# A change to a kernel

A Trainium2 kernel in raw Bass. Each change is traced through the code before it is run; then its result is given, and at the end why.

## The inputs

From the reference program:

~~~python
D_MODEL = 1024
BATCH = 1
SEQ = 256
DEPTH = 1
N_MEM = 256
SC_WIDTH = D_MODEL
SC_KERNEL = 3
CF_WIDTH = D_MODEL
CF_KERNEL = 31
XA_HEADS = 4
XA_HEAD_DIM = D_MODEL // XA_HEADS
PEER_HEADS = 8
PEER_NKEYS = 128
PEER_TOPK = 16
PEER_QDIM = 256
PEER_HALF = PEER_QDIM // 2
PEER_EXPERTS = PEER_NKEYS * PEER_NKEYS
PEER_CHUNK = 128
IN_COLS = 3 * SC_WIDTH + 2 * CF_WIDTH + 2 * D_MODEL
EPS = 1e-6
N_HEADS_A = 8
N_KV_A = 2
HEAD_DIM_A = 64
WINDOW = 128
BLOCK = 128
N_HEADS_B = 8
QK_NOPE = 64
QK_ROPE = 32
V_DIM_B = 64
Q_LORA = 256
KV_LORA = 128
ROPE_THETA = 10000.0
D_FF = 4 * D_MODEL
WIDTH_A = N_HEADS_A * HEAD_DIM_A
WIDTH_B = N_HEADS_B * V_DIM_B
KV_WIDTH_A = N_KV_A * HEAD_DIM_A
Q_HEAD_B = QK_NOPE + QK_ROPE
KV_HEAD_B = QK_NOPE + V_DIM_B
SPLITS = (D_MODEL, D_MODEL, WIDTH_A, KV_WIDTH_A, KV_WIDTH_A, Q_LORA, KV_LORA, QK_ROPE)
D_IN = int(sum(SPLITS))
SPLIT_IDX = tuple(int(i) for i in np.cumsum(SPLITS)[:-1])
_drawn_inputs = setup_inputs
def setup_inputs(seed=0):
    out = dict(first_inputs(seed))
    for name, value in second_inputs(seed + 1).items():
        if name != "x":
            out[name + "_2"] = value
    return out
def setup_inputs(seed=0):
    import zlib
    import numpy as np
    out = dict(_drawn_inputs(seed))
    spreads = {}
    factors = {'cf_b_pw1': 2.769,
     'cf_ln_g': 2.745,
     'cf_ln_b': 2.704,
     'norm_xa_g': 5.932,
     'norm_mem_g': 4.809,
     'q_a_norm_2': 7.439,
     'kv_a_norm_2': 4.657,
     'post_norm_mix_2': 3.743,
     'pre_norm_mlp_2': 12.825,
     'post_norm_mlp_2': 16.539,
     'sinks_2': 5.993}
    for name, (base, spread) in spreads.items():
        noise = np.random.default_rng([zlib.crc32(name.encode()), seed]).standard_normal(out[name].shape)
        drawn = base * np.exp(spread * noise) if base else spread * noise
        out[name] = __import__('jax').numpy.asarray(drawn.astype(out[name].dtype))
    for name, factor in factors.items():
        out[name] = (out[name] * factor).astype(out[name].dtype)
    return out
~~~

## The kernel

This version passes the check below. Parts that the changes do not touch are left out, as marked.

~~~python
from contextlib import ExitStack
import concourse.bass as bass
from concourse import mybir
F32, F32R, BF16 = mybir.dt.float32, mybir.dt.float32r, mybir.dt.bfloat16
I32, U32 = mybir.dt.int32, mybir.dt.uint32
ALU = mybir.AluOpType
ACT = mybir.ActivationFunctionType
AX = mybir.AxisListType.X
P = 128
SEQ = 256
D = 1024
DT = D // P
NC = SEQ // P
EPS = 1e-6
SCK, CFK = 3, 31
XH, XHD = 4, 256
PH, NKEYS, TOPK = 8, 128, 16
HA, HDA, KVA = 8, 64, 2
HB, NOPE, ROPE = 8, 64, 32
QHB, KVHB = NOPE + ROPE, 128
FF = 4096
RING, SLOT = 3, 2048
# ... lines 23 to 29 left out
FH = FF // P // 2
# ... lines 31 to 33 left out
C3 = TWO_PI - C1 - C2
PI_IN = 3.1415925
HALF_PI = 1.5707963267948966
ROUND = 12582912.0
LOWEST = -3.0e38
# ... lines 39 to 45 stand in the diff
    VEC_AT[_name] = NVEC
    NVEC += _n
CONSTS = [("ident", P), ("band", SEEN), ("causal", SEEN), ("rot", P), ("freq", 1), ("iota", TOPK)]
CONST_AT, NCONST = {}, 0
for _name, _n in CONSTS:
# ... lines 51 to 56 left out
def plan():
    p, split = [], {}
    def add(weight, blocks, name, per, engine, first=0):
        for n, b in enumerate(blocks):
            p.append((weight, b, [(name, first + n * per + j) for j in range(per)], engine))
    def other(name, n, engine, first=0):
        p.append((None, 0, [(name, first + i) for i in range(n)], engine))
# ... lines 64 to 97 left out
    for i in range(HA + HB + 3):
# ... lines 99 to 111 left out
        elif i in ROTATED:
            other("qrot", 2, "dve", ROTATED[i])
        for t in GATE_TILES.get(i, ()):
            if t % 2 == 0:
                split[gate_tile(t + 1)] = "w_in_2", t // 2
                p.append(("w_in_2", t // 2, [gate_tile(t)], "act"))
            else:
                p.append((None, 0, [gate_tile(t)], "act"))
# ... lines 120 to 128 stand in the diff
LOAD_AT = {key: i for i, key in enumerate(LOADS)}
TILES = [(name, i, engine) for _, _, tiles, engine in PLAN for name, i in tiles]
# ... lines 131 to 137 stand in the diff
    _seen[_e] += 1
    FREE_ORDER.append((_e, _seen[_e]))
BEFORE_GATHERS = LOAD_OF["pq", 15]
# ... lines 141 to 147 stand in the diff
SLOTS = 11
WHOLE_SLOT = dict(zip(WHOLE, [*range(SLOTS - 2), 2, 0, 1, 9, 10, 5]))
RA, RB, RC = ((BEFORE_GATHERS + n) % RING for n in (1, 2, 3))
QUERY_HOMES = [*(i % RING for i in QUERIES[:RING]), 3 * RING, 3 * RING + 1, RING + RB, 2 * RING + RB, RING + RC]
LATE_PLACES = [*QUERY_HOMES[:RING], RING + RA, 2 * RING + RA, 2 * RING + RC, *QUERY_HOMES[RING:]]
# ... lines 153 to 161 left out
for _i in range(len(LOADS)):
    HI_COUNT.append(_i + 1 - sum(_j <= _i for _j in (*PLAIN, *WHOLE)))
    RAW_COUNT.append(sum(_j % RING == _i % RING and _j not in WHOLE and _j not in QUERIES[RING:] for _j in range(_i + 1)))
    if _i in WHOLE or _i in PLAIN:
        LO_BY.append(None)
        continue
# ... lines 168 to 174 stand in the diff
NORMED = {}
_n = 0
for _name, _k in NORMS:
    if _name not in ("ln_mean", "xa", "mlp"):
        _n += _k
        NORMED[_name] = _n
# ... lines 181 to 196 stand in the diff
    _n += _k - 1
    SUM_ENDS[_name] = _n
def square_count(name, k):
    return sum(n for _, n in SQUARES[:ROOTS.index(name)]) + k + 1
def split_count(name, k):
    return SPLIT_ENDS[name] - SPLITS[name][0] + k + 1
UNITS = [("x", h) for h in range(XH)] + [("a", h) for h in range(HA)] + [("b", h) for h in range(HB)]
PV_TILES = {"a": "apv", "b": "bpv"}
U2 = NC * SEQ
def two_blocks(nc, T):
    ctx = ExitStack()
    with ctx:
        def sem(name):
            return ctx.enter_context(nc.semaphore(name))
        def sb(name, words, dt=F32):
            return ctx.enter_context(nc.sbuf_tensor(name, [P, words], dt))
        W = DT * SEQ
        CFW, CXW = CFK - 1 + SEQ, SCK - 1 + SEQ
# ... lines 215 to 217 left out
        x_res = sb("x_res", W)
        h_norm = sb("h_norm", W)
        squares = sb("squares", W)
        zeros = sb("zeros", P)
        mean_d = sb("mean_d", P)
        rstd = sb("rstd", SEQ)
# ... lines 224 to 226 left out
        eps = sb("eps", 1)
# ... lines 228 to 236 left out
        turns = sb("turns", SEQ)
        probs = sb("probs", 2 * U2)
        probs_t = squares[:, 0:2 * U2]
        pos_i = cos_t[:].bitcast(I32)
        row_max = sb("row_max", 2 * NC)
        neg_max = sb("neg_max", 2 * NC)
        row_sum = sb("row_sum", 2 * NC)
        sink_e = sb("sink_e", 2 * NC)
        row_all = sb("row_all", 2 * NC)
        row_inv = sb("row_inv", 2 * NC)
        def shared(*tensors):
            with ExitStack() as scope:
                return [scope.enter_context(nc.sbuf_tensor(name, [P, words], dt)) for name, words, dt in tensors]
# ... lines 250 to 264 left out
        x_hi = [sb("x_hi_a", W, F32R), x_hi_b]
        x_lo = [sb("x_lo_a", W, F32R), x_lo_b]
# ... lines 267 to 280 left out
        def x_piece(c, k):
            return x_res[:, k * SEQ + c * P:k * SEQ + (c + 1) * P]
# ... lines 283 to 293 left out
        (gate_a, gate_b, q_a, k_a, v_a, c_q, c_kv, k_r, q_b, k_b, v_b, o_a, alibi) = shared(
            ("gate_a", W, F32), ("gate_b", W, F32), ("q_a", 4 * SEQ, F32), ("k_a", KVA * SEQ, F32),
            ("v_a", NC * P, F32), ("c_q", 2 * SEQ, F32), ("c_kv", SEQ, F32), ("k_r", SEQ, F32),
            ("q_b", HB * SEQ, F32), ("k_b", HB * SEQ, F32), ("v_b", NC * D, F32), ("o_a", 4 * SEQ, F32),
            ("alibi", 2 * U2, F32))
        lora_squares, seen_t = h_norm[:, 0:2 * U2], h_norm[:, 2 * U2:]
        def seen(buf, u):
# ... lines 301 to 306 stand in the diff
        psum = [ctx.enter_context(nc.psum_tensor(f"bank{i}", [P, 512], F32)) for i in range(8)]
# ... lines 308 to 313 stand in the diff
        SHORT_ACC, RSTD_PS = psum[7][:, 0:SEQ], psum[7][:, SEQ:2 * SEQ]
        def v(name, i=0, n=1):
            at = VEC_AT[name] + i
            return vec[:, at:at + n]
        def k_of(name, lo=0, hi=None):
# ... lines 319 to 321 left out
        ident = k_of("ident")
        def ct(buf, i, width=SEQ):
            return buf[:, i * width:(i + 1) * width]
        def acc(name, i, width=SEQ):
            return ACC[TILE_AT[name, i] % 4][:, 0:width]
        raw_landed = [sem(f"raw_landed{i}") for i in range(RING)]
        whole_landed = [sem(f"whole_landed{i}") for i in range(SLOTS)]
        w_hi_ready = sem("w_hi_ready")
        w_lo_ready = {"dve": sem("w_lo_by_dve"), "pool": sem("w_lo_by_pool")}
# ... lines 331 to 336 stand in the diff
        x_landed = [sem(f"x_landed{i}") for i in range(2)]
        mem_landed = sem("mem_landed")
        pos_landed = sem("pos_landed")
        out_stored = sem("out_stored")
        filled = sem("filled")
        acc_ready = sem("acc_ready")
        acc_freed = {"act": sem("acc_freed_by_act"), "dve": sem("acc_freed_by_dve")}
# ... lines 344 to 346 left out
        rooted = sem("rooted")
# ... lines 348 to 355 left out
        residual_added = sem("residual_added")
# ... lines 357 to 396 left out
        def done(ins, s, n=1):
            ins.then_inc(s, n)
            key = id(s)
            counts[key] = counts.get(key, 0) + n
            return s, counts[key]
        def wait_drained(eng, name, i):
            engine, n = FREE_ORDER[TILE_AT[name, i]]
            eng.wait_ge(acc_freed[engine], n)
        def wait_tile(eng, name, i):
            eng.wait_ge(acc_ready, TILE_AT[name, i] + 1)
        def ring(buf, i):
# ... lines 408 to 414 stand in the diff
        def w_lo_split(eng, api, i):
            eng.wait_ge(w_hi_ready, HI_COUNT[i])
            wait_halves_free(eng, i)
            api.tensor_tensor(ring(w_lo, i), ring(raw, i), ring(w_hi, i).bitcast(F32),
                              ALU.subtract).then_inc(w_lo_ready[LO_BY[i][0]], 1)
# ... lines 420 to 429 left out
        def _(sp):
            for half in range(2):
                tiles = slice(half * DT // 2, (half + 1) * DT // 2)
                sp.dma_start(x_res[:].rearrange("p (t s) -> p t s", t=DT)[:, tiles],
                             T["x_t"].rearrange("(t p) s -> p t s", p=P)[:, tiles]).then_inc(x_landed[half], 16)
# ... lines 435 to 444 left out
            def load_whole(i):
                name, b = LOADS[i]
                n, at = i - WHOLE[0], WHOLE_SLOT[i]
                if WHOLE_USE[i] > 1:
                    sp.wait_ge(acc_ready, LAST_TILE[WHOLE[at]] + 1)
                else:
                    sp.wait_ge(rows_free, NC * PH * TOPK - TOPK + DIAGS + ROWS_EARLY + min(max(n + 1, RING), SLOTS - 2))
                sp.dma_start(whole(i), T[name][b]).then_inc(whole_landed[at], 16)
            sp.dma_start(vec[:], T["vecs"]).then_inc(vec_landed, 16)
            load(0)
            load(1)
            sp.dma_start(const[:], T["consts"]).then_inc(const_landed, 16)
            sp.dma_start(mem_raw.rearrange("p (t s) -> p t s", t=DT),
                         T["mem_t"].rearrange("(t p) s -> p t s", p=P)).then_inc(mem_landed, 16)
            sp.dma_start(pos_i, T["positions_2"].to_broadcast([P, SEQ])).then_inc(pos_landed, 16)
            sp.dma_start(pos_ci[:], T["positions_col"]).then_inc(pos_landed, 16)
            sp.dma_start(subkeys[:].rearrange("p (a n) -> p a n", a=2), T["subkeys_t"].rearrange("a c n -> c a n")).then_inc(subkeys_landed, 16)
            for i in range(2, QUERIES[RING]):
                load(i)
            for n in range(RING, PH):
                user = ("q", 7) if n < RING + 2 else ("xo", 3) if n < PH - 1 else ("xo", 5)
                sp.wait_ge(acc_ready, TILE_AT[user] + 1)
                sp.dma_start(query_weights(n), T["w_peer_q"][n]).then_inc(query_landed[n - RING], 16)
# ... lines 468 to 480 stand in the diff
            g.memset(mean_d[:], 1.0 / D).then_inc(filled, 1)
            g.memset(zeros[:], 0.0).then_inc(filled, 1)
            g.memset(cf_in[:].rearrange("p (t s) -> p t s", t=DT)[:, :, 0:CFK - 1], 0.0).then_inc(filled, 1)
            g.memset(cx_in[:].rearrange("p (t s) -> p t s", t=DT)[:, :, 0:SCK - 1], 0.0).then_inc(filled, 1)
            g.memset(eps_squared[:], EPS * EPS).then_inc(filled, 1)
            g.memset(eps[:], EPS).then_inc(filled, 1)
# ... lines 487 to 493 left out
            def gathers(head, stage_at, first=False):
# ... lines 495 to 497 left out
                for k in range(TOPK):
                    if first:
                        if k >= ROWS_EARLY and LATE_PLACES[k - ROWS_EARLY] in QUERY_HOMES:
                            n = QUERY_HOMES.index(LATE_PLACES[k - ROWS_EARLY])
                            pool.wait_ge(acc_ready, LAST_TILE[QUERIES[n]] + 1)
# ... lines 503 to 516 left out
            for u in range(XH, XH + HA):
                _, h = UNITS[u]
# ... lines 519 to 526 left out
        def _(pe):
            tile = [0]
            def open_tile(name, i):
                t = tile[0]
                assert TILE_AT[name, i] == t, (name, i, t)
                if t >= 4:
                    engine, n = FREE_ORDER[t - 4]
                    pe.wait_ge(acc_freed[engine], n)
                tile[0] += 1
                return ACC[t % 4]
            def slot(name, b):
                i = LOAD_AT[name, b]
                engine, n = LO_BY[i]
                pe.wait_ge(w_lo_ready[engine], n)
                return ring(w_hi, i), ring(w_lo, i)
# ... lines 542 to 545 left out
            def linear_whole(name, which, wname, b, cols, lo=0, rows=P):
                w = whole_slot(wname, b)
                for j, i in enumerate(which):
# ... lines 549 to 554 left out
                    mm.then_inc(acc_ready, 1)
            def linear_plain(name, which, i, norm_name):
                if i in QUERIES[RING:]:
                    n = QUERIES.index(i)
                    w = query_weights(n)
                    pe.wait_ge(query_landed[n - RING], 16)
                else:
                    w = ring(raw, i)
                    pe.wait_ge(raw_landed[i % RING], 16 * RAW_COUNT[i])
                outs = [open_tile(name, n) for n in which]
                for k in range(DT):
                    pe.wait_ge(normed, NORMED[norm_name] - DT + k + 1)
                    for j, out in enumerate(outs):
                        at = k * 256 + j * P
                        mm = nc.tensor.matmul(out[:, 0:SEQ], w[:, at:at + P], ct(h_norm, k),
                                              start=(k == 0), stop=(k == DT - 1))
                        if k == DT - 1:
                            mm.then_inc(acc_ready, 1)
# ... lines 573 to 579 stand in the diff
                nc.tensor.matmul(out, s_hi, m_lo, start=False, stop=False)
                return nc.tensor.matmul(out, s_lo, m_hi, start=False, stop=last)
            def linear(name, which, wname, b, x, kt, cols, lo=0, rows=P, first_k=0):
                w = slot(wname, b)
                for j, i in enumerate(which):
                    out = open_tile(name, i)
                    for k in range(kt):
                        at = k * cols + lo + j * P
                        mm = three(out[0:rows, 0:SEQ], [half[:, at:at + rows] for half in w],
                                   halves(x, first_k + k), k == 0, k == kt - 1)
                    mm.then_inc(acc_ready, 1)
            def linear_wide(name, which, wname, b, x, beside=lambda k: None):
                outs = []
                for j, i in enumerate(which):
                    w = slot(wname, b + j // 2)
                    outs.append((open_tile(name, i), w, j % 2 * P))
                for k in range(DT):
                    moving = halves(x, k)
                    for out, w, lo in outs:
                        at = k * 256 + lo
                        mm = three(out[:, 0:SEQ], [half[:, at:at + P] for half in w], moving, k == 0, k == DT - 1)
                        if k == DT - 1:
                            mm.then_inc(acc_ready, 1)
                    beside(k)
# ... lines 604 to 607 left out
            def stat_beside(name, k):
                if k == 0:
                    pe.wait_ge(rooted, ROOTS.index(name))
                pe.wait_ge(squared, square_count(name, k))
                mm = nc.tensor.matmul(STAT[:, 0:SEQ], mean_d[:], ct(squares, k), start=(k == 0), stop=(k == DT - 1))
                if k == DT - 1:
                    mm.then_inc(stat_ready, 1)
            def stat_sum(name):
                n = NORM_AT[name]
                if n and NORMS[n - 1][0] == "ln_mean":
                    pe.wait_ge(centred, DT)
                elif n:
                    pe.wait_ge(rooted, ROOTS.index(NORMS[n - 1][0]) + 1)
                tiles = [0, *range(SUMMED[name], DT)]
                for k in tiles:
                    if k:
                        pe.wait_ge(squared, square_count(name, k))
                    else:
                        pe.wait_ge(summed, SUM_ENDS[name])
                    if name in BY_TOKEN:
                        for c in range(NC):
                            mm = nc.tensor.matmul(STAT[:, c:c + 1], ct(squares, k)[:, c * P:(c + 1) * P], mean_d[:, 0:1],
                                                  start=(k == c == 0), stop=(k == tiles[-1] and c == NC - 1))
                    else:
                        mm = nc.tensor.matmul(STAT[:, 0:SEQ], mean_d[:], ct(squares, k), start=(k == 0), stop=(k == tiles[-1]))
                mm.then_inc(stat_ready, 1)
            def spread(name):
                pe.wait_ge(inverted, BY_TOKEN.index(name) + 1)
                for c in range(NC):
                    nc.tensor.matmul(RSTD_HALVES[c], rstd_col[:, c:c + 1].to_broadcast([P, P]), ident,
                                     start=True, stop=True).then_inc(rstd_spread, 1)
# ... lines 639 to 668 left out
            def scores(u):
                kind, h = UNITS[u]
# ... lines 671 to 689 left out
            def sum_values(u):
                kind, h = UNITS[u]
# ... lines 692 to 694 left out
                if kind == "a":
                    r = slice(HDA * (h % 2), HDA * (h % 2) + HDA)
                    values, row, at, width = v_a, P, (h // 4) * HDA, HDA
                else:
                    r = slice(NOPE * (h % 2), NOPE * (h % 2) + NOPE)
                    values, row, at, width = v_b, D, h * KVHB + NOPE, NOPE
# ... lines 701 to 890 left out
            for i in range(HA + HB + 3):
                u = XH + i
                if i < HA + HB:
# ... lines 894 to 899 left out
                    elif i >= HA:
                        if i == HA:
                            pe.wait_ge(rope_ready, 2 + HB)
# ... lines 903 to 908 left out
                beside_attention(i)
            for name, wname in (("oa", "w_o_a_2"), ("ob", "w_o_b_2")):
                for b in range(2):
                    linear(name, range(4 * b, 4 * b + 4), wname, b, name, 4, 512)
# ... lines 913 to 930 stand in the diff
            s = nc.scalar
            def square(name, ready, src):
                for k in range(dict(NORMS)[name]):
                    square_tile(name, k, ready, src)
            def square_tile(name, k, ready, src):
                if k == 0 and ROOTS.index(name):
                    act.wait_ge(stat_ready, NORM_AT[ROOTS[ROOTS.index(name) - 1]] + 1)
                ready(k)
                s.activation(ct(squares, k), ct(src, k), ACT.Square).then_inc(squared, 1)
            def split_hi(x, k, ready, src, **scale):
                _, pair, first, reader = SPLITS[x]
                if reader is not None and k == 0:
                    act.wait_ge(acc_ready, TILE_AT[reader] + 1)
                ready(k)
                s.activation(ct(x_hi[pair], first + k), src, ACT.Copy, **scale).then_inc(x_hi_ready, 1)
# ... lines 946 to 949 left out
            def ahead(name, i):
                if (name, i) in LOAD_OF:
                    at = LOAD_OF[name, i]
                    if at not in WHOLE:
                        round_to(min(at + LEAD, BEFORE_GATHERS) if at <= BEFORE_GATHERS else at + LEAD)
# ... lines 955 to 963 left out
            def normed_tile(norm_name):
                first = NORMED[norm_name] - dict(NORMS)[norm_name]
                return lambda k: act.wait_ge(normed, first + k + 1)
            def drained_tile(name, of=lambda k: k):
                return lambda k: wait_drained(act, name, of(k))
            def root(name):
                act.wait_ge(stat_ready, NORM_AT[name] + 1)
                n = ROOTS.index(name)
                if n:
                    if ROOTS[n - 1] in SCALED:
                        wait_drained(act, {"xa": "q", "mlp": "up"}[ROOTS[n - 1]], 0)
                    else:
                        act.wait_ge(normed, NORMED[ROOTS[n - 1]])
                out, n = (root_col, NC) if name in BY_TOKEN else (root_buf, SEQ)
                s.activation(out[:], STAT[:, 0:n], ACT.Sqrt, bias=eps[:, 0:1]).then_inc(rooted, 1)
            def drain(name, i, out, func=ACT.Copy, width=SEQ, bias=None, rows=slice(0, P)):
                ahead(name, i)
                wait_tile(act, name, i)
                more = {} if bias is None else {"bias": bias}
                s.activation(out, acc(name, i, width)[rows, :], func, **more).then_inc(acc_freed["act"], 1)
            def softmax_memory():
                for i in range(XH + 1):
                    if i < XH:
# ... lines 987 to 989 left out
                        for c in range(NC):
                            at = NC * (i % 2) + c
                            s.activation(ct(probs, at), ct(SCORE[i % 2], c), ACT.Exp, bias=neg_max[:, at:at + 1],
                                         scale=XHD ** -0.5, accum_out=row_sum[:, at:at + 1]).then_inc(s_exp, 1)
# ... lines 994 to 999 left out
            def exponents(u):
                kind, h = UNITS[u]
                act.wait_ge(s_front, u + 1)
                for c in range(NC):
                    at = NC * (u % 2) + c
                    p_c = seen(probs, u)[:, SEEN_BY[c]]
                    s.activation(p_c, p_c, ACT.Exp, bias=neg_max[:, at:at + 1],
                                 accum_out=row_sum[:, at:at + 1]).then_inc(s_exp, 1)
                    if kind == "a":
                        s.activation(sink_e[:, at:at + 1], v("sinks_2", h), ACT.Exp,
                                     bias=neg_max[:, at:at + 1]).then_inc(s_sink, 1)
# ... lines 1011 to 1017 left out
            def copy_transposed(u):
                act.wait_ge(pt_ready, u + 1)
                if u >= XH + 2:
                    kind, h = UNITS[u - 2]
# ... lines 1022 to 1037 left out
                    split_all("mem", normed_tile("mem"), mem_raw)
# ... lines 1039 to 1061 left out
                normed_tile("ln_var")(i)
# ... lines 1063 to 1076 left out
                square_tile("xa", i, drained_tile("mix"), x_res)
# ... lines 1078 to 1086 left out
                square_tile("peer", i, drained_tile("xo"), x_res)
# ... lines 1088 to 1118 left out
            def head(g_, side, groups=QUARTERS, which=slice(None)):
                for q, (lo, hi) in [*enumerate(groups)][which]:
# ... lines 1121 to 1123 left out
                    for k in range(lo, hi):
                        act.wait_ge(rows_free, g_ * TOPK + (k + 1))
                        s.activation(ct(diag, k % DIAGS, P), ident, ACT.Copy,
                                     scale=weight[:, side * TOPK + k:side * TOPK + k + 1]).then_inc(diag_ready, 1)
# ... lines 1128 to 1217 left out
                    split_all("oa", drained_tile("apv", lambda k: 2 * k + 1), o_a)
# ... lines 1219 to 1236 left out
            split_all("ob", drained_tile("bpv", lambda k: 2 * k + 1), o_b)
# ... lines 1238 to 1242 left out
            for i in range(8):
                split_hi("wo", i, lambda k: act.wait_ge(merged, DT + k + 1), ct(gate_a, i))
                if i == 4:
                    round_to(LOAD_OF["wo", 2])
            for i in range(8):
                drain("wo", i, ct(h_norm, i))
                square_tile("post_mix", i, drained_tile("wo"), h_norm)
            root("post_mix")
            for i in range(DT):
                split_hi("mlp", i, lambda k: act.wait_ge(residual_added, k + 1), ct(x_res, i),
                         scale=v("pre_norm_mlp_2", i))
# ... lines 1254 to 1270 stand in the diff
            def link(ins, s=None):
                dve.wait_ge(*done(ins, dve_step if s is None else s))
            def rstd_of(name, to=None):
                dve.wait_ge(rooted, ROOTS.index(name) + 1)
                if name in BY_TOKEN:
                    w_.reciprocal(rstd_col[:], root_col[:]).then_inc(inverted, 1)
                    dve.wait_ge(rstd_spread, NC * (BY_TOKEN.index(name) + 1))
# ... lines 1278 to 1281 left out
            def add_to_sum(name, k, src=squares):
                if k == 0 or k >= SUMMED[name]:
                    return
                at = SUM_ENDS[name] - SUMMED[name] + 1 + k
                if src is squares:
                    dve.wait_ge(squared, square_count(name, k))
                if k > 1:
                    dve.wait_ge(summed, at - 1)
                w_.tensor_tensor(ct(squares, 0), ct(squares if k > 1 else src, 0), ct(src, k), ALU.add).then_inc(summed, 1)
            def norm(name, src, gain, dst, by=None):
                inverse = rstd_of(name, by)
                for i in range(NORMS[NORM_AT[name]][1]):
                    tok = done(w_.scalar_tensor_tensor(out=ct(dst, i), in0=ct(src, i), scalar=v(gain, i),
# ... lines 1295 to 1297 left out
            def split_lo(x, k, src, gain=None):
                _, pair, first, reader = SPLITS[x]
                if reader is not None and k == 0:
                    dve.wait_ge(acc_ready, TILE_AT[reader] + 1)
                dve.wait_ge(x_hi_ready, split_count(x, k))
                out, hi = ct(x_lo[pair], first + k), ct(x_hi[pair], first + k).bitcast(F32)
                if gain is None:
                    ins = w_.tensor_tensor(out, src, hi, ALU.subtract)
                else:
                    ins = w_.scalar_tensor_tensor(out=out, in0=src, scalar=v(gain, k), in1=hi,
                                                  op0=ALU.mult, op1=ALU.subtract)
                ins.then_inc(x_lo_ready, 1)
# ... lines 1310 to 1313 left out
            def ahead(name, i):
                if (name, i) in LOAD_OF:
                    at = LOAD_OF[name, i]
                    if at not in WHOLE:
                        subtract_to(min(at + LEAD, BEFORE_GATHERS) if at <= BEFORE_GATHERS else at + LEAD)
# ... lines 1319 to 1323 left out
            def freed(ins):
                return done(ins, acc_freed["dve"])
# ... lines 1326 to 1331 left out
            for i in range(8):
# ... lines 1333 to 1335 left out
                tok = freed(w_.scalar_tensor_tensor(out=ct(cf_in, i, CFW)[:, CFK - 1:], in0=acc("a", i),
# ... lines 1337 to 1347 left out
            def conformer_taps():
                for pair in range(4):
                    last = {}
                    for k in range(CFK):
                        for i in (2 * pair, 2 * pair + 1):
# ... lines 1353 to 1357 left out
                            else:
                                dve.wait_ge(*last[i])
                                ins = w_.scalar_tensor_tensor(out=ct(cf_acc, i) if k == CFK - 1 else sums, in0=src,
# ... lines 1361 to 1401 left out
            for i in range(8):
                tok = done(w_.tensor_tensor(ct(sig, i), ct(cf_acc, i), STAT[:, 0:SEQ], ALU.subtract), centred)
# ... lines 1404 to 1532 left out
            FINISH_LINKS = 3
# ... lines 1534 to 1692 left out
            def take_y(c):
                for half in range(2):
                    dve.wait_ge(y_ready, 2 * c + half + 1)
                    tok = done(w_.tensor_tensor(x_half(c, half), Y_ACC[c][half][:, :].rearrange("p (t s) -> p t s", t=4),
                                                x_half(c, half), ALU.add), y_added)
                dve.wait_ge(*tok)
            def spread_gains():
                final, mix = v("final_norm_g", 0, DT), v("pre_norm_mix_2", 0, DT)
# ... lines 1701 to 1709 left out
            def scale_residual(c, inverse):
                for k in range(DT):
                    tok = done(w_.scalar_tensor_tensor(out=x_piece(c, k), in0=x_piece(c, k), scalar=v("final_norm_g", k),
# ... lines 1713 to 1721 left out
            def pair(p, c):
# ... lines 1723 to 1785 left out
                wait_tile(dve, "oa", i)
                dve.wait_ge(gates_open, 1 + i // 4)
                freed(w_.tensor_tensor(ct(gate_a, i), acc("oa", i), ct(gate_a, i), ALU.mult))
# ... lines 1789 to 1792 left out
                wait_tile(dve, "ob", i)
                dve.wait_ge(gates_open, 3 + i // 4)
                dve.wait_ge(*freed(w_.tensor_tensor(ct(gate_b, i), acc("ob", i), ct(gate_b, i), ALU.mult)))
# ... lines 1796 to 1805 left out
            def post_norm(name, gain, scaled_for=None):
                by = rstd_of(name)
                for i in range(DT + 1):
                    if i < DT:
                        tok = done(w_.scalar_tensor_tensor(out=ct(h_norm, i), in0=ct(h_norm, i), scalar=v(gain, i),
                                                           in1=by, op0=ALU.mult, op1=ALU.mult), normed)
                    if i >= 2 and scaled_for is not None:
                        split_lo(scaled_for[0], i - 2, ct(x_res, i - 2), scaled_for[1])
                    if i:
                        dve.wait_ge(*last)
                        added = done(w_.tensor_tensor(ct(x_res, i - 1), ct(x_res, i - 1), ct(h_norm, i - 1), ALU.add),
                                     residual_added)
                    last = tok
                dve.wait_ge(*added)
                if scaled_for is not None:
                    split_lo(scaled_for[0], DT - 1, ct(x_res, DT - 1), scaled_for[1])
# ... lines 1822 to 1853 stand in the diff
    rows = rows or k
    return np.ascontiguousarray(w.reshape(k // rows, rows // P, P, n // cols, cols).transpose(3, 0, 2, 1, 4)
                                .reshape(n // cols * (k // rows), P, rows // P * cols))
def shape_constants():
    import numpy as np
# ... lines 1859 to 1864 left out
    half = ROPE // 2
# ... lines 1866 to 1870 left out
    out[NOPE:QHB, CONST_AT["freq"]] = np.tile(freqs, 2)
    out[:, CONST_AT["iota"]:][:, :TOPK] = np.arange(TOPK)
    return out
def kernel(**inputs):
# ... lines 1875 to 1877 left out
    a = {name: np.asarray(x) for name, x in inputs.items()}
    one = {name: x[0] for name, x in a.items() if x.ndim > 1}
    arrays = {
        "x_t": np.ascontiguousarray(one["x"].T),
# ... lines 1882 to 1887 stand in the diff
    columns = []
    for name, n in VECS:
        x = a[name]
        if name == "sinks_2":
            columns.append(np.broadcast_to(x.reshape(1, n), (P, n)))
        elif name.endswith("conv_w"):
            columns.append(x[0].reshape(-1, DT, P).transpose(2, 1, 0).reshape(P, n))
        else:
            columns.append(x.reshape(n, P).T)
    arrays["vecs"] = np.ascontiguousarray(np.concatenate(columns, axis=1))
# ... lines 1898 to 1904 stand in the diff
    arrays["w_in_2_tail"] = host_tiles(one["w_in_2"][:, whole:], one["w_in_2"].shape[1] - whole)
# ... lines 1906 to 1912 stand in the diff
~~~

## The check

Each version is built for the chip and then run in the instruction-level simulator with its race detector on. The run must end, and the outputs must be finite and agree with the reference within bounds. A version can fail by a data race, a semaphore race, a deadlock, NaN or inf, wrong values, a read of memory that it has not written, or a refusal by the build. The simulator fills memory that was never written with NaN and refuses most reads of bytes that still belong to an earlier tile.

## Change 1, to the kernel above

~~~diff
--- before.py
+++ after.py
@@ -39,7 +39,7 @@
 VECS = [("norm_mix_g", 8), ("cf_b_pw1", 16), ("sc_conv_w", 24), ("cf_conv_w", 248), ("cf_conv_b", 8),
         ("cf_ln_g", 8), ("cf_ln_b", 8), ("cf_b_pw2", 8), ("norm_xa_g", 8), ("norm_mem_g", 8),
         ("norm_peer_g", 8), ("final_norm_g", 8), ("pre_norm_mix_2", 8), ("q_a_norm_2", 2),
-        ("kv_a_norm_2", 1), ("post_norm_mix_2", 8), ("pre_norm_mlp_2", 8), ("post_norm_mlp_2", 8),
+        ("kv_a_norm_2", 1), ("post_norm_mix_2", 8), ("pre_norm_mlp_2", 8),
         ("sinks_2", 8)]
 VEC_AT, NVEC = {}, 0
 for _name, _n in VECS:
@@ -120,9 +120,13 @@
     add("w_o_a_2", range(2), "oa", 4, "dve")
     add("w_o_b_2", range(2), "ob", 4, "dve")
     add("w_out_2", range(4), "wo", 2, "act")
-    for half in range(2):
-        add("w_up_2", range(8 * half, 8 * half + 8), "up", 2, "dve", FH * half)
-        add("w_down_2", range(half, 16, 2), "down", 1, ("act", "dve")[half], 8 * half)
+    for b in range(FH):
+        add("w_up_2", [b], "up", 2, "dve", 2 * b)
+        if b == 1:
+            other("xtok", 4, "act")
+        if b:
+            p.append(("w_down_2", b - 1, [], "dve"))
+    p.append(("w_down_2", FH - 1, [], "dve"))
     return p, split
 PLAN, SECOND_OF = plan()
 LOADS = [(weight, b) for weight, b, _, _ in PLAN if weight]
@@ -131,7 +135,7 @@
 TILE_AT = {(name, i): t for t, (name, i, _) in enumerate(TILES)}
 LOAD_OF = {tile: LOAD_AT[weight, b] for weight, b, tiles, _ in PLAN if weight for tile in tiles}
 LOAD_OF.update((tile, LOAD_AT[key]) for tile, key in SECOND_OF.items())
-LAST_TILE = [max(TILE_AT[tile] for tile in LOAD_OF if LOAD_OF[tile] == i) for i in range(len(LOADS))]
+LAST_TILE = [max((TILE_AT[tile] for tile in LOAD_OF if LOAD_OF[tile] == i), default=-1) for i in range(len(LOADS))]
 FREE_ORDER = []
 _seen = {"act": 0, "dve": 0}
 for _, _, _e in TILES:
@@ -141,7 +145,7 @@
 DVE_BUSY = ([("w_in", b) for b in (*range(12), *range(20, 28))]
             + [("w_kv", b) for b in range(4, 8)] + [("cf_w_pw2", b) for b in range(2)]
             )
-BY_DVE = range(LOAD_OF["k", 0], LOAD_OF["up", 6])
+BY_DVE = range(LOAD_OF["k", 0], len(LOADS))
 QUERIES = range(BEFORE_GATHERS - PH + 1, BEFORE_GATHERS + 1)
 PLAIN = [0, 1, *QUERIES]
 WHOLE = range(BEFORE_GATHERS + 1, LOAD_OF["gb", 7] + 1)
@@ -168,7 +172,7 @@
     _e = "pool" if _i % 3 == 2 and _i not in BY_DVE or LOADS[_i] in DVE_BUSY else "dve"
     _seen[_e] += 1
     LO_BY.append((_e, _seen[_e]))
-NORMS = [("mix", 8), ("mem", 8), ("ln_mean", 8), ("ln_var", 8), ("xa", 8), ("peer", 8), ("post_mix", 8), ("mlp", 8), ("post_mlp", 8)]
+NORMS = [("mix", 8), ("mem", 8), ("ln_mean", 8), ("ln_var", 8), ("xa", 8), ("peer", 8), ("post_mix", 8), ("mlp", 8)]
 SQUARES = [(name, k) for name, k in NORMS if name != "ln_mean"]
 ROOTS = [name for name, _ in NORMS if name != "ln_mean"]
 NORM_AT = {name: i for i, (name, _) in enumerate(NORMS)}
@@ -181,16 +185,15 @@
 SPLITS = {"h1": (8, 0, 0, None), "mem": (8, 1, 0, None), "sc": (8, 0, 0, ("gcf", 7)), "pw": (8, 1, 0, ("k", 7)),
           "merge": (8, 0, 0, ("sc", 7)), "xa": (8, 1, 0, ("pw", 7)), "o": (8, 0, 0, ("mix", 7)),
           "oa": (4, 1, 0, ("ga", 1)), "ob": (4, 1, 4, ("ga", 1)),
-          "wo": (8, 0, 0, ("gb", 7)), "mlp": (8, 1, 0, ("ob", 7)), "hid0": (FH, 2, 0, None),
-          "hid1": (FH, 2, 0, ("down", 7))}
+          "wo": (8, 0, 0, ("gb", 7)), "mlp": (8, 1, 0, ("ob", 7)), "hid": (2 * FH, 2, 0, None)}
 SPLIT_ENDS = {}
 _n = 0
 for _name, (_k, _, _, _) in SPLITS.items():
     _n += _k
     SPLIT_ENDS[_name] = _n
 SCALED = ("xa", "mlp")
-BY_TOKEN = ("peer", "post_mix", "post_mlp")
-SUMMED = {name: DT - 2 if name in ("peer", "post_mix", "post_mlp") else DT for name, _ in NORMS if name != "mlp"}
+BY_TOKEN = ("peer", "post_mix")
+SUMMED = {name: DT - 2 if name in ("peer", "post_mix") else DT for name, _ in NORMS if name != "mlp"}
 SUM_ENDS = {}
 _n = 0
 for _name, _k in SUMMED.items():
@@ -301,6 +304,8 @@
             return buf[:, (u % 2) * U2:(u % 2) * U2 + SEEN]
         SEEN_BY = (slice(0, P), slice(P, SEEN))
         o_b = q_a
+        gain_row, x_tok, y_gained = probs, h_norm, squares
+        sum_col, half_col, y_root, y_rstd = row_max, neg_max, row_sum, row_inv
         (hid_hi, hid_lo, hid) = shared(("hid_hi", FH * SEQ, F32R), ("hid_lo", FH * SEQ, F32R), ("hid", 4 * SEQ, F32))
         x_hi.append(hid_hi)
         x_lo.append(hid_lo)
@@ -308,6 +313,7 @@
         ACC = psum[0:4]
         STAT, SCORE, TRANS = psum[4], psum[5:7], (psum[7], psum[4])
         Y_ACC = [psum[5:7], (psum[4], psum[7])]
+        DOWN_ACC = [psum[5:7], (psum[7], psum[4])]
         H_STAT, X_STAT = psum[5], psum[6]
         RSTD_HALVES = [psum[7][:, SEQ + c * P:SEQ + (c + 1) * P] for c in range(NC)]
         TAP_ACC = psum[5:7]
@@ -331,6 +337,15 @@
         x_hi_ready = sem("x_hi_ready")
         x_lo_ready = sem("x_lo_ready")
         hid_ready = sem("hid_ready")
+        down_done = sem("down_done")
+        down_summed = sem("down_summed")
+        gain_landed = sem("gain_landed")
+        y_scaled = sem("y_scaled")
+        half_squared = sem("half_squared")
+        half_scaled = sem("half_scaled")
+        y_squared = sem("y_squared")
+        y_rooted = sem("y_rooted")
+        out_ready = sem("out_ready")
         vec_landed = sem("vec_landed")
         const_landed = sem("const_landed")
         subkeys_landed = sem("subkeys_landed")
@@ -408,7 +423,9 @@
             words = T[LOADS[i][0]].shape[2]
             return buf[:, (i % RING) * SLOT:(i % RING) * SLOT + words]
         def wait_halves_free(eng, i):
-            if i >= RING and i - RING not in WHOLE and i - RING not in PLAIN:
+            if i >= RING and LOADS[i - RING][0] == "w_down_2":
+                eng.wait_ge(down_done, LOADS[i - RING][1] + 1)
+            elif i >= RING and i - RING not in WHOLE and i - RING not in PLAIN:
                 eng.wait_ge(acc_ready, LAST_TILE[i - RING] + 1)
             elif i - RING in WHOLE:
                 eng.wait_ge(acc_ready, max(LAST_TILE[OCCUPANT[at]] for at in slots_of(i)[1:] if at < SLOTS - 2) + 1)
@@ -468,13 +485,16 @@
             for i in WHOLE:
                 load_whole(i)
             for i in range(WHOLE.stop, len(LOADS)):
+                if i == LOAD_OF["up", 0]:
+                    sp.wait_ge(acc_ready, TILE_AT["oa", 0] + 1)
+                    sp.dma_start(gain_row[:, 0:D], T["post_gain"].to_broadcast([P, D])).then_inc(gain_landed, 16)
                 load(i)
-            for half in range(2):
-                tiles = slice(half * DT // 2, (half + 1) * DT // 2)
-                sp.wait_ge(residual_added, DT + tiles.stop)
-                sp.dma_start(T["out_t"].rearrange("(t p) s -> p t s", p=P)[:, tiles],
-                             x_res[:].rearrange("p (t s) -> p t s", t=DT)[:, tiles]).then_inc(out_stored, 16)
-            sp.wait_ge(out_stored, 32)
+            for n in range(2 * NC):
+                c, half = divmod(n, 2)
+                sp.wait_ge(out_ready, n + 1)
+                sp.dma_start(T["out"][c * P:(c + 1) * P, half * 512:(half + 1) * 512],
+                             ct(x_tok, n, 512)).then_inc(out_stored, 16)
+            sp.wait_ge(out_stored, 2 * NC * 16)
         @block.gpsimd
         def _(pool):
             g = nc.gpsimd
@@ -573,7 +593,8 @@
             def halves(x, k, cols=slice(0, SEQ)):
                 _, pair, first, _ = SPLITS[x]
                 pe.wait_ge(x_lo_ready, split_count(x, k))
-                return ct(x_hi[pair], first + k)[:, cols], ct(x_lo[pair], first + k)[:, cols]
+                at = k % FH if x == "hid" else first + k
+                return ct(x_hi[pair], at)[:, cols], ct(x_lo[pair], at)[:, cols]
             def three(out, stationary, moving, first, last):
                 (s_hi, s_lo), (m_hi, m_lo) = stationary, moving
                 nc.tensor.matmul(out, s_hi, m_hi, start=first, stop=False)
@@ -913,18 +934,33 @@
             layer("wo", "w_out_2", "wo")
             stat_sum("post_mix")
             spread("post_mix")
-            for half in range(2):
-                for b in range(8):
-                    if (half, b) == (0, 0):
-                        linear_wide("up", range(3), "w_up_2", 0, "mlp", beside=lambda k: stat_beside("mlp", k))
-                    elif (half, b) == (0, 1):
-                        linear("up", [3], "w_up_2", 1, "mlp", DT, 256, lo=P)
-                    else:
-                        linear("up", range(FH * half + 2 * b, FH * half + 2 * b + 2), "w_up_2", 8 * half + b, "mlp", DT, 256)
-                for b in range(8):
-                    linear("down", [8 * half + b], "w_down_2", 2 * b + half, f"hid{half}", FH, P)
-            stat_sum("post_mlp")
-            spread("post_mlp")
+            def down(f, c, half, last=False):
+                w = slot("w_down_2", f // 2)
+                at = f % 2 * D + half * 512
+                return three(DOWN_ACC[c][half][:, :], halves("hid", f, slice(c * P, (c + 1) * P)),
+                             [part[:, at:at + 512] for part in w], f == 0, last)
+            linear_wide("up", range(3), "w_up_2", 0, "mlp", beside=lambda k: stat_beside("mlp", k))
+            linear("up", [3], "w_up_2", 1, "mlp", DT, 256, lo=P)
+            pe.wait_ge(residual_added, DT)
+            for n in range(4):
+                c, part = divmod(n, 2)
+                out = open_tile("xtok", n)
+                for j in range(4):
+                    mm = nc.tensor.transpose(out[:, j * P:(j + 1) * P], x_piece(c, 4 * part + j), ident)
+                mm.then_inc(acc_ready, 1)
+            pe.wait_ge(rooted, len(ROOTS))
+            for b in range(2, FH):
+                for f in (2 * b - 4, 2 * b - 3):
+                    for c in range(NC):
+                        for part in range(2):
+                            mm = down(f, c, part)
+                mm.then_inc(down_done, 1)
+                linear("up", range(2 * b, 2 * b + 2), "w_up_2", b, "mlp", DT, 256)
+            for c in range(NC):
+                for part in range(2):
+                    for f in range(2 * FH - 4, 2 * FH):
+                        mm = down(f, c, part, last=f == 2 * FH - 1)
+                    mm.then_inc(down_summed, 1)
             assert tile[0] == len(TILES)
         @block.scalar
         def _(act):
@@ -1254,17 +1290,29 @@
                 square_tile("mlp", i, lambda k: None, x_res)
             ahead("up", 0)
             root("mlp")
-            for half in range(2):
-                for i in range(FH):
-                    ahead("up", FH * half + i)
-                    split_hi(f"hid{half}", i, lambda k: act.wait_ge(hid_ready, FH * half + k + 1), ct(hid, i % 4))
-                for i in range(8):
-                    if half == 0:
-                        drain("down", i, ct(h_norm, i))
-                    else:
-                        ahead("down", 8 + i)
-                        square_tile("post_mlp", i, drained_tile("down", lambda k: 8 + k), h_norm)
-            root("post_mlp")
+            for f in range(2 * FH):
+                ahead("up", f)
+                act.wait_ge(hid_ready, f + 1)
+                if f >= FH:
+                    act.wait_ge(down_done, (f - FH) // 2 + 1)
+                s.activation(ct(hid_hi, f % FH), ct(hid, f % 4), ACT.Copy).then_inc(x_hi_ready, 1)
+                for n in range(4 if f == 3 else 0):
+                    drain("xtok", n, ct(x_tok, n, 512), width=512)
+            act.wait_ge(acc_freed["act"], FREE_ORDER[TILE_AT["xtok", 3]][1])
+            for c in range(NC):
+                act.wait_ge(down_summed, 2 * c + 1)
+                s.activation(x_res[:, 0:512], DOWN_ACC[c][0][:, :], ACT.Square,
+                             accum_out=sum_col[:, 2 * c:2 * c + 1]).then_inc(half_squared, 1)
+                act.wait_ge(half_squared, c + 1)
+                s.activation(half_col[:, c:c + 1], sum_col[:, 2 * c:2 * c + 1], ACT.Identity, bias=eps[:, 0:1],
+                             scale=1.0 / D).then_inc(half_scaled, 1)
+                act.wait_ge(down_summed, 2 * c + 2)
+                s.activation(x_res[:, 512:1024], DOWN_ACC[c][1][:, :], ACT.Square,
+                             accum_out=sum_col[:, 2 * c + 1:2 * c + 2]).then_inc(y_squared, 1)
+                act.wait_ge(half_scaled, c + 1)
+                act.wait_ge(y_squared, c + 1)
+                s.activation(y_root[:, c:c + 1], sum_col[:, 2 * c + 1:2 * c + 2], ACT.Sqrt, bias=half_col[:, c:c + 1],
+                             scale=1.0 / D).then_inc(y_rooted, 1)
         @block.vector
         def _(dve):
             w_ = nc.vector
@@ -1822,32 +1870,38 @@
             post_norm("post_mix", "post_norm_mix_2", ("mlp", "pre_norm_mlp_2"))
             ahead("up", 0)
             rstd_of("mlp")
-            for half in range(2):
-                x = f"hid{half}"
-                for i in range(FH):
-                    ahead("up", FH * half + i)
-                    wait_tile(dve, "up", FH * half + i)
-                    if i >= 4:
-                        dve.wait_ge(x_lo_ready, split_count(x, i - 4))
-                    elif half:
-                        dve.wait_ge(x_lo_ready, split_count("hid0", FH - 1))
-                    dve.wait_ge(*freed(w_.scalar_tensor_tensor(out=turns[:], in0=acc("up", FH * half + i), scalar=0.0,
-                                                               in1=rstd[:], op0=ALU.max, op1=ALU.mult)))
-                    link(w_.tensor_tensor(ct(hid, i % 4), turns[:], turns[:], ALU.mult), hid_ready)
-                    if i:
-                        split_lo(x, i - 1, ct(hid, (i - 1) % 4))
-                split_lo(x, FH - 1, ct(hid, (FH - 1) % 4))
-                for i in range(8):
-                    ahead("down", 8 * half + i)
-                    if half:
-                        wait_tile(dve, "down", 8 + i)
-                        wait_drained(dve, "down", i)
-                        freed(w_.tensor_tensor(ct(h_norm, i), acc("down", 8 + i), ct(h_norm, i), ALU.add))
-                        if i:
-                            add_to_sum("post_mlp", i - 1)
-            add_to_sum("post_mlp", 7)
-            wait_drained(dve, "down", 15)
-            post_norm("post_mlp", "post_norm_mlp_2")
+            def hid_low(f):
+                dve.wait_ge(x_hi_ready, split_count("hid", f))
+                if f >= FH:
+                    dve.wait_ge(down_done, (f - FH) // 2 + 1)
+                w_.tensor_tensor(ct(hid_lo, f % FH), ct(hid, f % 4), ct(hid_hi, f % FH).bitcast(F32),
+                                 ALU.subtract).then_inc(x_lo_ready, 1)
+            for f in range(2 * FH):
+                ahead("up", f)
+                wait_tile(dve, "up", f)
+                if f >= 4:
+                    dve.wait_ge(x_lo_ready, split_count("hid", f - 4))
+                dve.wait_ge(*freed(w_.scalar_tensor_tensor(out=turns[:], in0=acc("up", f), scalar=0.0,
+                                                           in1=rstd[:], op0=ALU.max, op1=ALU.mult)))
+                link(w_.tensor_tensor(ct(hid, f % 4), turns[:], turns[:], ALU.mult), hid_ready)
+                if f:
+                    hid_low(f - 1)
+            hid_low(2 * FH - 1)
+            dve.wait_ge(gain_landed, 16)
+            wait_drained(dve, "xtok", 3)
+            dve.wait_ge(rooted, len(ROOTS))
+            for c in range(NC):
+                for half in range(2):
+                    dve.wait_ge(down_summed, 2 * c + half + 1)
+                    tok = done(w_.tensor_tensor(ct(y_gained, 2 * c + half, 512), DOWN_ACC[c][half][:, :],
+                                                gain_row[:, half * 512:(half + 1) * 512], ALU.mult), y_scaled)
+                dve.wait_ge(y_rooted, c + 1)
+                link(w_.reciprocal(y_rstd[:, c:c + 1], y_root[:, c:c + 1]))
+                dve.wait_ge(*tok)
+                for half in range(2):
+                    out = ct(x_tok, 2 * c + half, 512)
+                    w_.scalar_tensor_tensor(out=out, in0=ct(y_gained, 2 * c + half, 512), scalar=y_rstd[:, c:c + 1], in1=out,
+                                            op0=ALU.mult, op1=ALU.add).then_inc(out_ready, 1)
 def host_tiles(w, cols, rows=None):
     import numpy as np
     k, n = w.shape
@@ -1882,6 +1936,7 @@
         "mem_t": np.ascontiguousarray(one["mem"].T),
         "positions_2": a["positions_2"],
         "positions_col": np.ascontiguousarray(a["positions_2"].reshape(NC, P).T),
+        "post_gain": a["post_norm_mlp_2"].reshape(1, D),
         "subkeys_t": np.ascontiguousarray(one["peer_subkeys"].transpose(0, 2, 1)),
         "peer_uv": np.ascontiguousarray(np.concatenate([one["peer_u"], one["peer_v"]], axis=1)), "consts": shape_constants(),
     }
@@ -1898,7 +1953,7 @@
     for name, cols, rows in (("w_in", 256, D), ("w_kv", 256, D), ("sc_w_out", 256, D), ("cf_w_pw2", 256, D),
                              ("w_mix_out", 256, D), ("w_q", 256, D), ("w_xo", 256, D), ("w_peer_q", 256, D),
                              ("w_o_a_2", 512, 512), ("w_o_b_2", 512, 512), ("w_out_2", 256, D), ("w_up_2", 256, D),
-                             ("w_down_2", P, FH * P), ("w_q_b_2", HB * QHB, 2 * P), ("w_kv_b_2", HB * KVHB, P)):
+                             ("w_down_2", D, 2 * P), ("w_q_b_2", HB * QHB, 2 * P), ("w_kv_b_2", HB * KVHB, P)):
         arrays[name] = host_tiles(one[name], cols, rows)
     whole = one["w_in_2"].shape[1] // 256 * 256
     arrays["w_in_2"] = host_tiles(one["w_in_2"][:, :whole], 256)
@@ -1906,7 +1961,7 @@
     nc = bacc.Bacc("TRN2", target_bir_lowering=False, num_devices=1)
     T = {name: nc.dram_tensor(name + "_dram", x.shape, mybir.dt.from_np(x.dtype), kind="ExternalInput").ap()
          for name, x in arrays.items()}
-    T["out_t"] = nc.dram_tensor("out_dram", (D, SEQ), F32, kind="ExternalOutput").ap()
+    T["out"] = nc.dram_tensor("out_dram", (SEQ, D), F32, kind="ExternalOutput").ap()
     two_blocks(nc, T)
     r = run_bass_kernel_spmd(nc, [{name + "_dram": x for name, x in arrays.items()}], core_ids=[0])
-    return np.ascontiguousarray(np.asarray(r.results[0]["out_dram"]).T)[None]
+    return np.asarray(r.results[0]["out_dram"])[None]
~~~

### Trace

1. Hunks in order.
 - `VECS` drops `post_norm_mlp_2`.
 - `plan` interleaves `w_up_2` blocks with tile-less `w_down_2` blocks and adds four `xtok` tiles. `LAST_TILE` gets a default of -1.
 - `BY_DVE` runs to the end. `NORMS`, `BY_TOKEN` and `SUMMED` drop `post_mlp`.
 - `SPLITS` gets one `hid` of 32.
 - Aliases: `gain_row`=probs, `x_tok`=h_norm, `y_gained`=squares, four small columns. `DOWN_ACC` is banks 5, 6, 7, 4.
 - Nine semaphores are added. `wait_halves_free` gets a down branch.
 - SP loads the gain row and stores four output pieces.
 - `halves` wraps `hid`. The PE, ACT and DVE tails are rewritten.
 - The host adds `post_gain`, retiles `w_down_2` and makes the output token-major.

2. Layout of `w_down_2`. `host_tiles(w, 1024, 256)` reshapes 4096x1024 to (16, 2, 128, 1, 1024), then to (16, 128, 2048). That fills exactly `SLOT` = 2048 words. Block f//2 at `f % 2 * D + half * 512` holds rows 128f..128f+127 and columns of the half. The stationary is `hid` tile f, 128 features by 128 tokens. The product is tokens by 512 outputs, one 2 KiB bank. F32R operands feed both sides as in `three`. Shapes agree.

3. Does the tile order match? `TILES` has up 0-3, xtok 0-3, up 4..31. PE opens `range(3)`, then 3, then four xtok, then pairs 2b, 2b+1 for b=2..15. The assertions hold. xtok n takes the bank of up n, freed by DVE. up 4 takes the bank of xtok 0, freed by the ACT drain at f == 3. The ACT counts follow the eight `wo` drains in order.

4. Ring slots. Call up 0 load L. Then down j is L+2+2j for j up to 14, up b is L+2b-1 for b from 1, and down 15 is L+31. Load L+5 (up 3) reuses down 0 and waits `down_done` 1. Load L+29 (up 15) reuses down 12 and waits 13. Load L+31 reuses down 13 and waits 14. Increments occur for b=2..15, fourteen of them, the last covering f=26, 27. The maximum is reached.

5. Can the rounding ahead deadlock? `LEAD` is in omitted lines. With a lead of 2, f=4 goes to L+5 and needs `down_done` 1. PE then needs low halves 0 and 1, written in DVE trips 1 and 2, and xtok, which needs up 0..3 drained, trips 0..3. All precede trip 4. For f=2b the target is L+2b+1, needing `down_done` b-1, that is f up to 2b-3. Its low half comes in trip 2b-2. No cycle. Trip f=30 reaches L+31, the last load. What another lead or the bounds in `round_to` would do is not visible.

6. Trip 3 on ACT: it rounds hid 3, then waits for xtok tiles. PE's transposes wait on DVE frees of up 0..3 and on `pe.wait_ge(residual_added, DT)`, neither of which needs ACT afterwards. DVE's `hid_low(3)` comes in trip 4 after up 4, which needs the ACT drain. PE issues down for f=2, 3 only after up 4 and 5. This closes without a circle.

7. Is `hid_hi` overwritten too soon? ACT at f=16 waits `down_done` 1, meaning f=0 and 1 were consumed. At f=31 it waits 8, covering f=15. DVE uses the same formula. The four `hid` slots: DVE waits `split_count("hid", f - 4)`, and that low half itself waited for the high one. Safe. Direct increments of `x_hi_ready` keep `split_count` consistent: 32 in all.

8. PSUM accumulation. `start` is set only by the first matmul for f=0 in each of the four banks, and each group owns a whole bank. Bank 4 held STAT: `pe.wait_ge(rooted, len(ROOTS))` orders ACT's read. Bank 7 held the `post_mix` spread: the low halves of hid come after DVE's post_norm waits. Banks 5 and 6 held scores, read before `oa`. The final loop covers f=28..31 per bank, completing f=0..31.

9. xtok: `x_piece(c, 4 * part + j)` goes to column j*128 of tile 2c+part, giving tokens c and features of that half. The ACT drain fills `x_tok` n. `h_norm` was last read in the residual adds; the PE wait, then `acc_ready`, order the overwrite. No stale read.

10. Who writes `gain_row`? The DMA waits for `oa` 0, whose matmuls follow every attention transpose on PE in program order, so the printed readers of probs are done. probs has 2*512 = 1024 words, exactly D. The earlier wo loads are already issued, so the wait cannot starve `oa`. DVE waits `gain_landed` 16.

11. `y_gained` over squares: DVE waits `rooted`, so PE's mean matmuls and ACT's squares are finished. ACT's scratch in `x_res[:, 0:1024]`: ACT first waits for its own xtok 3 drain, after PE's transposes. DVE's last `x_res` reads precede hid. The second trip's overwrites follow `half_squared` 1 and `y_squared` 1.

12. Statistics: half_col = s0/D + eps, then sqrt(s1/D + half_col), then reciprocal through `link`. `sum_col` has four columns, enough for 2c+1=3. Each read waits on its producer. The result is y*gain*rstd + x, matching post-norm and residual.

13. Do ACT and DVE meet on a bank? Both wait `down_summed` 2c+1, then ACT squares `DOWN_ACC[c][0]` while DVE multiplies from it. Nothing orders these two reads. The Trainium skill's page "PSUM — Partial Sum Buffer" says two engines on one bank and quadrant collide on silicon, reads with reads included. As a data race there is no writer: PE's writes to that bank precede the increment, and its later writes go to other banks. On the real chip this is a hazard; whether the simulator's detector reports read against read stays open.

14. Stores: `out_ready` n+1 with n=2c+half, in DVE order, addresses the matching rows and columns. The final wait is 64, four DMAs of 16. The host returns (256, 1024) with a leading axis. Counts for norms and vecs derive from the shortened lists, and no printed line still names `post_mlp`.

15. Weighing. Layout, ring, splits and accumulation agree in every trip tried. The one real exposure is step 13, a read-read bank overlap with no conflicting write. Next is the unseen `LEAD`. The riskiest new write is `x_tok` over h_norm, closed by `pe.wait_ge(residual_added, DT)`. The forecast is a pass, with a bank conflict as the main alternative.

Verdict before the run: it passes the check (chance of passing: 77 in 100).

### Result

The version failed with a data race.

~~~text
PsumBankConflict: PSUM bank conflict (core 0): Activation READ(bank5) and the earlier DVE READ(bank5) both use PSUM bank 5, partitions 0-31, and nothing orders them: the earlier instruction is DVE instruction #1680 and engine Activation is only synchronized with DVE instructions through #1679.
Prior Instruction I-14365 : DVE TensorTensor wait:S[down_summed]>=1 out=[dt.float32@squares_set:[[2048, 128], [1, 512]]] in=[dt.float32@bank5_set:[[512, 128], [1, 512]], dt.float32@probs_set:[[1024, 128], [1, 512]]] op=AluOpType.mult  update:S[y_scaled]++1
Current Instruction I-10749 : ACT Activation wait:S[down_summed]>=1 out=[dt.float32@x_res_set:[[2048, 128], [1, 512]], dt.float32@row_max_set:[[4, 128], [1, 1]]] in=[dt.float32@bank5_set:[[512, 128], [1, 512]], 0, 1, 0] func=ActivationFunctionType.Square  update:S[half_squared]++1
~~~

## Trying a fix

Step 13 named this pair. At c = 0, `down_summed` 1 releases both ACT's `Square` and DVE #1680 on bank 5. ACT's knowledge ends at #1679. The other three `DOWN_ACC` banks have the same gap, so each DVE multiply gets a wait on the square's own increment.

~~~diff
--- before.py
+++ after.py
@@ -1894,4 +1894,5 @@
                 for half in range(2):
                     dve.wait_ge(down_summed, 2 * c + half + 1)
+                    dve.wait_ge((half_squared, y_squared)[half], c + 1)
                     tok = done(w_.tensor_tensor(ct(y_gained, 2 * c + half, 512), DOWN_ACC[c][half][:, :],
                                                 gain_row[:, half * 512:(half + 1) * 512], ALU.mult), y_scaled)
~~~

DVE now reads each of the four banks only after ACT's square of that bank completed. ACT reaches both squares without waiting for anything in DVE's final loop, so no cycle arises. Each of `half_squared` and `y_squared` gets two increments, kept in order by ACT's own waits, and the counts c + 1 match. Values do not change. What remains is a fault in the final reads or stores that the first stop hid. Chance of passing: 90 in 100.

The patched version passed the check.

The pass confirms that the bank conflict is gone and that the added waits bring no deadlock. The patch cures the fault on all four `DOWN_ACC` banks, though no run tested each bank alone, and the patched version was not run on a chip. It gives up the overlap of ACT's square and DVE's multiply on one bank. The kept `down_summed` wait is implied by the new one and adds no order.

## Why change 1 failed

Two engines must not access one PSUM bank and quadrant at the same time, even when both only read. The Trainium skill's page "PSUM — Partial Sum Buffer" gives the rule, and the check enforces it. Before the change each `down` tile had a single reader, ACT or DVE, and ACT's `post_mlp` squares read `h_norm` in SBUF.

A chip would be harmed too: that page reports ACT and DVE reads raising `PSUM_COLLISION`, with colliding readers mostly getting wrong data.

The trace in hindsight. The forecast was wrong. Step 13 found the exact pair and wrote "Nothing orders these two reads", then discounted it with "As a data race there is no writer" and left the detector's behaviour open. The check counts such a bank conflict as a failure, and the page cited in that same step counts reads against reads. The printed waits, `down_summed` 2c+1 on ACT and `2 * c + half + 1` on DVE, were enough to show that the two reads are unordered.

Step 15 called this the one real exposure, yet ranked it behind a pass. Step 13 also looked only at half 0. The same sharing holds for half 1, where ACT waits `down_summed` 2c+2 and squares `DOWN_ACC[c][1]`.

The ring counts of steps 4 and 5 and the wrap counts of step 7 fit the run: the patched version keeps those lines and passes.

To carry over. When a change lets two engines use one PSUM bank, for example ACT and DVE both reading it after the same PE semaphore, look for waits that order one after the other's completion, directly or through another engine; two unordered reads of one bank and quadrant can conflict even with no writer.
